# A change to a kernel

A Trainium2 kernel in raw Bass. Each change is traced through the code before it is run; then its result is given, and at the end why.

## The inputs

From the reference program:

~~~python
D_MODEL = 1024
BATCH = 1
SEQ = 256
DEPTH = 2
CHUNK = 64
N_A_LAYERS = DEPTH // 2
N_B_LAYERS = DEPTH - N_A_LAYERS
A_HEADS = 8
A_HEAD_K = 128
A_HEAD_V = 128
A_QK_WIDTH = A_HEADS * A_HEAD_K
A_V_WIDTH = A_HEADS * A_HEAD_V
A_CONV = 4
A_CONV_WIDTH = 2 * A_QK_WIDTH + A_V_WIDTH
A_IN_WIDTH = 2 * A_QK_WIDTH + 2 * A_V_WIDTH + 2 * A_HEADS
B_HEADS = 16
B_HEAD_DIM = 64
B_WIDTH = B_HEADS * B_HEAD_DIM
LEFT_CHUNKS = 8
BAND = (LEFT_CHUNKS + 1) * CHUNK
REL_CLIP = 256
FFN_DIM = 2816
FFN_CONV = 3
EPS = 1e-6
NEG_INF = -1e30
DEPTH_2 = 1
CTX_LEN = 256
GRID_W = 64
RET_HEADS = 4
RET_DK = 128
RET_DV = 128
RET_CHUNK = 128
RET_W = RET_HEADS * RET_DV
RET_SCALE = RET_DK ** -0.5
ATT_HEADS = 8
ATT_KV_HEADS = 2
ATT_GROUP = ATT_HEADS // ATT_KV_HEADS
ATT_HD = 64
ATT_W = ATT_HEADS * ATT_HD
ATT_SCALE = ATT_HD ** -0.5
Q_BLOCK = 128
MIX_W = RET_W + ATT_W
D_FF = 4 * D_MODEL
ROPE_BASE = 10000.0
RQ_OFF = 0
RK_OFF = RQ_OFF + RET_HEADS * RET_DK
RG_OFF = RV_OFF + RET_W
def setup_inputs(seed=0):
    out = dict(first_inputs(seed))
    for name, value in second_inputs(seed + 1).items():
        if name != "x":
            out[name + "_2"] = value
    return out
def setup_inputs(seed=0):
    import zlib
    import numpy as np
    out = dict(_drawn_inputs(seed))
    spreads = {}
    factors = {'a_out_norm': 4.377,
     'kv_norm': 8.0,
     'b_norm': 8.0,
     'b_rel_bias': 4.945,
     'f_norm': 2.922,
     'f_conv_b': 5.925,
     'final_norm': 2.784,
     'norm1_g_2': 8.0,
     'norm2_g_2': 8.0,
     'ret_gn_g_2': 8.0,
     'q_norm_g_2': 8.0,
     'k_norm_g_2': 8.0,
     'final_norm_g_2': 2.738}
    for name, (base, spread) in spreads.items():
        noise = np.random.default_rng([zlib.crc32(name.encode()), seed]).standard_normal(out[name].shape)
        drawn = base * np.exp(spread * noise) if base else spread * noise
        out[name] = jnp.asarray(drawn.astype(out[name].dtype))
    for name, factor in factors.items():
        out[name] = (out[name] * factor).astype(out[name].dtype)
    return out
~~~

## The kernel

This version passes the check below. Parts that the changes do not touch are left out, as marked.

~~~python
from contextlib import ExitStack, contextmanager
import numpy as np
import concourse.bass as bass
from concourse import mybir
F32 = mybir.dt.float32
F32R = mybir.dt.float32r
ALU = mybir.AluOpType
ACT = mybir.ActivationFunctionType
AX = mybir.AxisListType.X
P = 128
SEQ = 256
TT = SEQ // P
D = 1024
KD = D // P
# ... lines 15 to 30 left out
BLOCKS = {}
# ... lines 32 to 35 left out
    BLOCKS[_name] = (_n, _count)
# ... lines 37 to 43 left out
    for name, (b, count) in BLOCKS.items():
# ... lines 45 to 52 left out
BANK = {}
_e = 0
for _name, (_b, _count) in BLOCKS.items():
    BANK[_name] = _e
# ... lines 57 to 59 left out
MOD_TILES = 48
# ... lines 61 to 67 left out
COLS = {}
# ... lines 69 to 89 left out
STAGED = {}
_s = 0
for _name in ("qkv", "wo_a", "up0", "wo_b", "up1", "wo_c", "ff1"):
    STAGED[_name] = _s
    _s += BLOCKS[_name][1]
STAT = {n: i for i, n in enumerate(("f0", "kv", "f1", "ctx", "x2", "n1", "n2", "fin"))}
TURN = {n: i for i, n in enumerate(("a", "f0", "kv", "f1", "ctx", "n1", "n2"))}
SCALED = {n: i for i, n in enumerate(("a", "f0", "kv", "q", "f1", "ctx", "n1", "n2"))}
GAINED = {n: i for i, n in enumerate(("a", "f0", "kv", "q", "f1", "n2"))}
SHIFTED = {n: i for i, n in enumerate(("ctx", "n1"))}
READY = {}
_c = 0
for _name in SCALED:
    READY[_name] = _c
# ... lines 104 to 108 left out
OUT_UNITS = ((0, 1), (1, 1), (2, 1), (0, 0), (1, 0), (2, 0), (3, 1), (3, 0))
OUT_BANKS = (0, 2, 1, 3)
OUT_AHEAD = ((6, 7), (8,), (9,))
DOWN_TURN_BANKS = (4, 6, 5, 7)
RES = {"down0": 4, "down1": 8, "x2": 10, "ff2": 15, "fin": 16}
# ... lines 114 to 119 stand in the diff
LAST_TURN = {"f0": "wo_a", "f1": "wo_b"}
HALVES = (slice(0, 64), slice(64, 128))
DECAYS = (2, 3, 0, 1)
RET_BANKS = (0, 3, 0, 3)
RET_OUT = (2, 2, 2, 1)
# ... lines 125 to 135 left out
class Steps:
    def __init__(self, eng, sem):
        self.eng, self.sem, self.n, self.base = eng, sem, 0, 0
    def put(self, ins):
        ins.then_inc(self.sem, 1)
        self.n += 1
        return self.n
    def wait(self, n):
        self.eng.wait_ge(self.sem, self.base + n)
    def do(self, ins):
        self.wait(self.put(ins))
    @contextmanager
    def loop(self, i, turns, each):
        first = self.n
        self.base = i * each
        yield
# ... lines 152 to 159 stand in the diff
        between()
    n = (count - head) // 4
    tail = 4 if n == 1 or before_last else 0
    n -= tail // 4
    if n > 0:
        with eng.Fori(0, n) as i:
            if steps is None:
                for j in range(4):
                    body(i, head + j)
            else:
                with steps.loop(i, n, 4 * each):
                    for j in range(4):
                        body(i, head + j)
    for j in range(count - tail, count) if count > head else ():
        if before_last and j == count - 1:
            before_last()
        body(0, j)
def one(m):
    return bass.ds(m, 1)
def build(nc, a, out):
    with ExitStack() as ctx:
        def sb(name, shape, dt=F32, where=ctx):
            return where.enter_context(nc.sbuf_tensor(name, shape, dt))
        def sem(name):
            return ctx.enter_context(nc.semaphore(name))
# ... lines 185 to 189 left out
        xH = sb("xH", [P, KD, SEQ], F32R)
        xL = sb("xL", [P, KD, SEQ], F32R)
# ... lines 192 to 195 left out
        stage = sb("stage", [P, 2, 2, SEQ])
# ... lines 197 to 199 left out
        modc = sb("modc", [P, MOD_TILES, 2])
# ... lines 201 to 209 left out
        rdiag, rcol = rd[:, 0], rd[:, 1]
# ... lines 211 to 215 left out
        def place(kib, *names):
            with ExitStack() as s:
                if kib:
                    sb(f"pad_{names[0][0]}", [P, int(kib * 256)], where=s)
                return [sb(*n, where=s) for n in names]
        xn, xv, qk_t, rv, sg, aqkv, cakv = place(
            0, ("xn", [P, TT, D]), ("xv", [P, KD, SEQ]), ("qk_t", [P, TT, D]), ("rv", [P, TT, 512]), ("sg", [P, TT, 512]),
            ("aqkv", [P, TT, 768]), ("cakv", [P, TT, 256]))
        akT, dec, st_r, st_a, st_p = place(
            40, ("akT", [P, 512]), ("dec", [P, 4, TT, RET_H]), ("st_r", [P, 4, 8]), ("st_a", [P, TT, 2, 12]), ("st_p", [P, 3, 4]))
        yL, = place(22.1875, ("yL", [P, KD, SEQ], F32R))
        yH, = place(47.9375, ("yH", [P, KD, SEQ], F32R))
        row_f1, = place(43.75, ("row_f1", [P, D]))
        ctx_in, _, xcH, xcL, xvc, wt, tb, rows_c = place(
# ... lines 230 to 232 left out
        ckv, aqn, asq = place(0, ("ckv", [P, TT, D]), ("aqn", [P, TT, 10, ATT_D]), ("asq", [P, 12, ATT_D]))
        aqT, = place(43.75, ("aqT", [P, 4, SEQ]))
        rope, = place(56, ("rope", [P, TT, D]))
        rqT, rkT, sT01, o_r, kcn, rt = place(
            64.1875, ("rqT", [P, RET_H, SEQ]), ("rkT", [P, RET_H, SEQ]), ("sT01", [P, 2, 512]), ("o_r", [P, TT, RET_H, P]),
            ("kcn", [P, TT, 2, ATT_D]), ("rt", [P, 4, 10, 32]))
        s_fb, = place(81.1875, ("s_fb", [P, 2, RET_H, P]))
        sT3, = place(86.1875, ("sT3", [P, 512]))
        sT = (sT01[:, 0], sT01[:, 1], rd[:].rearrange("p a n -> p (a n)"), sT3[:])
        ap_, = place(8, ("ap_", [P, 2, TT, 512]))
        apT = [x[:].rearrange("p a b n -> p (a b) n") for x in (stage, cv)]
# ... lines 244 to 249 stand in the diff
            sb("pad_m", [P, 2 * TT * D], where=s)
            baw = sb("baw", [P, KD, 16], where=s)
            baH = sb("baH", [P, KD, 16], F32R, where=s)
            baL = sb("baL", [P, KD, 16], F32R, where=s)
# ... lines 254 to 266 left out
        sel = stage[:].rearrange("p a b n -> p (a b n)")[:, 0:7 * P].rearrange("p (k n) -> p k n", k=7)
        q_sq_rows = tok[:, :, 0:8].rearrange("p t h n -> p h t n")
        P_ = feat[:, 16:24, :].rearrange("p a (b c) -> p (a b) c", b=2)
        ctx_sq, = place(64.1875, ("ctx_sq", [P, TT, D]))
        modw2, = place(80.1875, ("modw2", [P, MOD_RING, D]))
# ... lines 272 to 287 left out
        ps = [ctx.enter_context(nc.psum_tensor(f"ps{b}", [P, 512], F32)) for b in range(8)]
# ... lines 289 to 305 left out
        unit_done = sem("unit_done")
        bank_free = sem("bank_free")
        unstaged = sem("unstaged")
# ... lines 309 to 318 left out
        x_bank = sem("x_bank")
        r_dve = sem("r_dve")
        r_pe = sem("r_pe")
        r_done = sem("r_done")
        tap_done = sem("tap_done")
# ... lines 324 to 329 stand in the diff
        hf_done = sem("hf_done")
        win_done = sem("win_done")
        x_hi = sem("x_hi")
        x_ready = sem("x_ready")
        res_done = sem("res_done")
# ... lines 335 to 425 left out
        def U(name):
            return 2 * BLOCKS[name][0]
# ... lines 428 to 444 left out
        def _(sp):
# ... lines 446 to 452 left out
            def feature_major(name, w, at):
                wk = w.rearrange("(k p) n -> p k n", p=P)
                def body(i, j):
# ... lines 456 to 458 left out
            def token_major(name, w, c0, order=None):
                wk = w.rearrange("(k p) n -> p k n", p=P)
                def body(i, j):
# ... lines 462 to 474 left out
            def rows_of(name, w):
                wk = w.rearrange("(k p) n -> k p n", p=P)
                def body(i, j):
# ... lines 478 to 504 left out
        def _(pe):
            mm = nc.tensor.matmul
            def three(o, l, r, first, last, check=False):
                mm(o, l[0], r[0], start=first, stop=False, skip_group_check=check)
                mm(o, l[0], r[1], start=False, stop=False, skip_group_check=check)
                return mm(o, l[1], r[0], start=False, stop=last, skip_group_check=check)
            def bank(name, i, j):
                e = BANK[name] + j
                if not (isinstance(i, int) and e < 4):
                    pe.wait_ge(bank_free, i * 4 + (e - 3))
                return ps[e % 4]
# ... lines 516 to 518 left out
            def row_scale(name):
                e = r_order.index(name)
                pe.wait_ge(bank_free, BANK[name])
                pe.wait_ge(r_dve, 2 * e + 2)
                mm(ps[(BANK[name] + 3) % 4][:, 0:SEQ], K_["ones"], rdiag[:], start=True, stop=True).then_inc(r_pe, 1)
            def first_block(b, name, x, n):
                if n == "a":
                    for f in range(2):
                        w = [y.rearrange("p (k n) -> p k n", k=KD) for y in w_unit(0, 8, U(name) + f)]
                        for k in range(KD):
                            if f == 0 and k % 2 == 0:
                                pe.wait_ge(x_ready, READY[n] + k // 2 + 1)
# ... lines 531 to 535 left out
                for k in range(KD):
                    if k == 3 and n in LAST_TURN:
                        pe.wait_ge(unstaged, STAGED[LAST_TURN[n]] + 4)
                        turn_pair(3, AUX + 3)
                    if k % 2 == 0:
                        pe.wait_ge(x_ready, READY[n] + k // 2 + 1)
# ... lines 542 to 546 left out
            def feature_major(name, x, between=None, n=None, ahead_of=None, before_last=None):
                def body(i, j):
# ... lines 549 to 581 left out
            def token_major(name, x, after=None, needs=None, halves=(0, 1)):
                def body(i, j):
# ... lines 584 to 587 left out
            def last_products(count, acc):
# ... lines 589 to 594 left out
                for j in tiles:
                    w[j] = w_unit(0, 4, U("ff2") + j)
                    pe.wait_ge(a_lo, ACTS["ff2"] + j + 1)
# ... lines 598 to 606 left out
            def down(name, count, between=None):
                acc = [ps[AUX + 2 * t + c] for t in range(TT) for c in range(2)]
                def body(i, j):
# ... lines 610 to 612 left out
                    for t in range(TT):
                        for c in range(2):
                            if first and name == "ff2":
                                pe.wait_ge(bank_free, BANK["ff1"] + FF2_TILES // 2 - 3 + 2 * t + c)
# ... lines 617 to 646 left out
            def turn_added(name, j):
                for b in {0: (), 1: (0,), 2: (1,), 3: (2,) if name in LAST_TURN.values() else (2, 3)}[j]:
                    pe.wait_ge(unstaged, STAGED[name] + b + 1)
# ... lines 650 to 658 left out
            def ready(n):
                pe.wait_ge(x_ready, READY[n] + 4)
            def gate_sums():
                pe.wait_ge(g_dve, 4)
                pe.wait_ge(bank_free, BANK["qkv"] + 9)
# ... lines 664 to 732 left out
            def delta_pe():
# ... lines 734 to 747 left out
                for e, l in enumerate(LEVELS):
# ... lines 749 to 757 left out
                    for g in range(4):
                        if e == 0 and g == 0:
                            pe.wait_ge(bank_free, BANK["z"] + 4)
# ... lines 761 to 819 left out
            def band_scores(i):
                pe.wait_ge(bank_free, BANK["q"] + i // 2 + 1)
# ... lines 822 to 837 left out
            def band_y(i):
                pe.wait_ge(bank_free, BANK["v"] + i // 2 + 1)
# ... lines 840 to 887 left out
            def ret_turn(part):
                pe.wait_ge(y_rows, part + 1)
# ... lines 890 to 905 left out
            def win_pe(X, C, Z):
                bw = BANK["win"]
                def weights(u, k):
                    return [y.rearrange("p (k n) -> p k n", k=k) for y in w_unit(0, 8, U("win") + u)]
# ... lines 910 to 1012 left out
                for u in (0, 1):
                    pe.wait_ge(x_ready, READY["n1"] + 2 * u + 2)
                    narrow(3, u, X).then_inc(unit_done, 1)
                for u in (2, 3):
                    wide((0, 3), u, X, 1 if u == 2 else None).then_inc(unit_done, 1)
                for u in (4, 5):
                    wide((1, 2), u, C)
                    wide((0, 3), u, X).then_inc(unit_done, 1)
                for u in range(6, 10):
                    wide((1, 2), u, X, 3 if u == 6 else None).then_inc(unit_done, 1)
                for u in range(10, 14):
                    wide((0, 3), u, C, 5 if u == 10 else None)
                    wide((1, 2), u, X, 7 if u == 10 else None).then_inc(unit_done, 1)
# ... lines 1026 to 1030 left out
                wide((0, 3), 14, X, 9).then_inc(unit_done, 1)
                states()
                att_turn(0)
                wide((0, 3), 15, X).then_inc(unit_done, 1)
# ... lines 1035 to 1038 left out
                wide((0, 3), 16, X, rows=(1,)).then_inc(unit_done, 1)
# ... lines 1040 to 1042 left out
                wide((0, 3), 17, X).then_inc(unit_done, 1)
                pe.wait_ge(m_tact, 1)
                narrow(1, 18, X).then_inc(unit_done, 1)
                att_turn(1)
                narrow(1, 19, X).then_inc(unit_done, 1)
# ... lines 1048 to 1055 left out
                narrow(1, 20, X, (1,)).then_inc(unit_done, 1)
# ... lines 1057 to 1068 left out
                narrow(1, 21, X, (1,)).then_inc(unit_done, 1)
# ... lines 1070 to 1081 left out
            X, Y = [xH, xL], [yH, yL]
            X, Y = [xH, xL], [yH, yL]
# ... lines 1084 to 1110 left out
            band_out(X)
            feature_major("up1", Y, n="f1")
            def context_turned():
                pe.wait_ge(bank_free, BANK["win"])
                turn_rows("ctx", ctx_in, 0)
            down("down1", F_TILES, between=context_turned)
            ready("ctx")
            win_pe(X, [xcH, xcL], [zH, zL])
            def mixer_out(x):
# ... lines 1120 to 1130 left out
                for part, tiles in ((0, (2, 3)), (1, (0, 1))):
                    pe.wait_ge(y_ready, RET_Y + part + 1)
# ... lines 1133 to 1135 left out
                for u in range(4, 8):
# ... lines 1137 to 1139 left out
                    if u >= 5:
                        pair = u - 5
                        pe.wait_ge(unstaged, STAGED["wo_c"] + pair + 1)
                        turn_pair(pair, AUX + pair)
            def shifted_up():
                def weights(i, c):
                    return [y.rearrange("p (k n) -> p k n", k=KD) for y in w_unit(i, 8, c)]
                def tile(o, w, k):
                    mm(o[:, 0:SEQ + 2], w[0][:, k], nH[:, k, 0:SEQ + 2], start=k == 0, stop=False, skip_group_check=True)
                    mm(o[:, 0:SEQ], w[0][:, k], nL[:, k], start=False, stop=False, skip_group_check=True)
# ... lines 1150 to 1155 stand in the diff
                    if isinstance(i, int) and j == 0:
                        w = [weights(i, U("ff1") + f) for f in range(2)]
                        for k in range(KD):
                            if k == 3:
                                pe.wait_ge(unstaged, STAGED["wo_c"] + 4)
                                turn_pair(3, AUX + 3)
                            if k % 2 == 0:
                                pe.wait_ge(x_ready, READY["n2"] + k // 2 + 1)
# ... lines 1164 to 1167 left out
                    else:
                        for f in range(2):
                            w = weights(i, U("ff1") + 2 * j + f)
                            for k in range(KD):
                                last = tile(o[f], w, k)
# ... lines 1173 to 1179 stand in the diff
        @block.scalar
        def _(act):
            st = Steps(act, act_s)
            fn = nc.scalar.activation
            def hi(i, per, c):
# ... lines 1185 to 1190 left out
            def ahead(i, c):
                hi(i, 8, c + SPLIT)
                hi(i, 8, c + SPLIT + 1)
            def blocks(name, evacuate, after=None):
                def body(i, j):
                    act.wait_ge(unit_done, i * 8 + (U(name) + 2 * j + 2))
                    evacuate(i, j, ps[(BANK[name] + j) % 4]).then_inc(bank_free, 1)
                    ahead(i, U(name) + 2 * j)
                    if after:
                        after(i, j)
                turns(act, BLOCKS[name][1], body)
            def turned_pair(n, turn, b, bank, gain, oH):
                act.wait_ge(x_ready, READY[n])
                act.wait_ge(turned, 4 * TURN[turn] + b + 1)
                for k in (2 * b, 2 * b + 1):
                    last = fn(oH[:, k], ps[bank][:, (k % 2) * SEQ:(k % 2 + 1) * SEQ], ACT.Identity, scale=gain(k))
                last.then_inc(x_bank, 1)
            def added(name, n, gain, done=(2, 4, 6, 8)):
                def part(j):
                    act.wait_ge(unstaged, STAGED[name] + j + 1)
# ... lines 1211 to 1215 left out
                for j in range(4):
# ... lines 1217 to 1222 left out
                    act.wait_ge(unstaged, STAGED[name] + j - 1)
# ... lines 1224 to 1235 left out
            def projected(name):
                def part(j):
                    act.wait_ge(unstaged, STAGED[name] + j + 1)
# ... lines 1239 to 1245 left out
                for j in range(4):
# ... lines 1247 to 1251 left out
                    if j < 3:
                        act.wait_ge(unit_done, U(name) + OUT_DONE[j])
                        act.wait_ge(unstaged, STAGED[name] + j - 1)
# ... lines 1255 to 1266 left out
            def staging(name, func=ACT.Copy, after=None, before=None, before_last=None, unrolled=False):
                def body(i, j):
# ... lines 1269 to 1272 left out
                    if not (isinstance(i, int) and n < 2):
                        act.wait_ge(unstaged, i * 4 + (n - 1))
                    b = ps[(BANK[name] + j) % 4]
                    fn(stage[:, n % 2].rearrange("p a b -> p (a b)"), b[:], func).then_inc(bank_free, 1)
# ... lines 1277 to 1286 left out
            def made(name, m):
                if name == "ff2":
                    act.wait_ge(unstaged, STAGED["ff1"] + m // 2 + 1)
                else:
                    act.wait_ge(prod_done, PRODS[name] + m + 1)
            def first_tiles(name):
                def parts():
                    made(name, SPLIT - 1)
                    for m in range(SPLIT):
                        fn(aH[:, m], act_a[:, m], ACT.Copy).then_inc(a_hi, 1)
                return parts
            def down(name, count, context=None):
                def part(i, j):
# ... lines 1300 to 1303 left out
                def body(i, j):
# ... lines 1305 to 1321 left out
            def scaled(n, turn, gain, bias, oH, xv=xv, banks=(4, 5, 6, 7)):
                if READY[n]:
                    act.wait_ge(x_ready, READY[n])
# ... lines 1325 to 1332 left out
                for b in range(4):
                    if b < 2:
# ... lines 1335 to 1338 left out
                        st.wait(s)
# ... lines 1340 to 1405 left out
            def delta_act():
# ... lines 1407 to 1410 left out
                def banks(first, bank, o):
                    for hb in range(2):
                        act.wait_ge(scan_pe, first + hb)
                        cp(o(4 * hb), ps[bank + hb][:].rearrange("p (a b) -> p a b", a=4)).then_inc(scan_act, 1)
# ... lines 1415 to 1449 left out
            def band_hi(i):
                act.wait_ge(y_pe, BAND_Y + i + 1)
                cp(xH[:, i], ps[ATT_PAIR[i % 2][1]][:, 256:512]).then_inc(y_hi, 1)
            def values_and_band():
# ... lines 1454 to 1460 left out
                act.wait_ge(bank_free, BANK["v"])
                st.wait(st.n)
# ... lines 1463 to 1480 left out
            def win_act():
# ... lines 1482 to 1489 left out
                def out(bank, o):
                    cp(o, ps[bank][:]).then_inc(bank_free, 1)
                def out2(bank, o):
                    cp(o, ps[bank][:].rearrange("p (t n) -> p t n", t=TT)).then_inc(bank_free, 1)
# ... lines 1494 to 1526 left out
                def ret_turned(n, bank, o):
                    act.wait_ge(m_turn, n)
                    cp(o[:, 0:2].rearrange("p a b -> p (a b)"), ps[bank][:]).then_inc(m_tact, 1)
                junk = rope[:].rearrange("p t (n c) -> p (t n) c", c=P)
                def ret_stats(step):
                    if step == "sum":
                        act.wait_ge(m_od, 2)
                    else:
                        act.wait_ge(gn_dve, 1 if step == "square" else 2)
# ... lines 1536 to 1545 left out
                def ret_hi(part):
                    act.wait_ge(y_pe, RET_Y + part + 1)
                    n = DECAYS[2 * part]
                    cp(zH[:, n:n + 2].rearrange("p a b -> p (a b)"), ps[RET_TURNED[part]][:]).then_inc(y_hi, 1)
# ... lines 1550 to 1656 left out
            def silu_a(i, j):
                n = STAGED["qkv"] + j
                act.wait_ge(unstaged, i * 4 + (n + 1))
                fn(feat[:, bass.ds((i * 4 + j) * 2, 2)], cv[:, n % 2], ACT.Silu).then_inc(silu_done, 1)
            def input_block(j):
# ... lines 1662 to 1669 left out
                if j >= 2:
                    act.wait_ge(unstaged, j - 1)
                cp(stage[:, j % 2].rearrange("p a b -> p (a b)"), b[:]).then_inc(bank_free, 1)
# ... lines 1673 to 1686 left out
            def ffn(l):
# ... lines 1688 to 1692 left out
                def silu(i, j):
                    act.wait_ge(unstaged, i * 4 + (STAGED[up] + j + 1))
                    o = cv[:, (STAGED[up] + j) % 2, 0]
                    fn(o, o, ACT.Silu).then_inc(silu_done, 1)
                def body(i, j):
                    ahead(i, U(up) + 2 * j)
                    n, m = STAGED[up] + j, i * 4 + j
                    act.wait_ge(bank_free, i * 4 + (BANK[up] + j + 1))
                    if not (isinstance(i, int) and j < 2):
                        act.wait_ge(prod_done, i * 4 + (PRODS[down_] + j - 1))
                    for f in range(2):
                        c = m + f * F_TILES
                        fn(cv[:, n % 2, f], stage[:, n % 2, f], ACT.Identity,
                           scale=cols[:, one(COLS[wname][0] + (F_TAPS - 1) * 2 * F_TILES + c)],
                           bias=cols[:, one(COLS[f"f_bias{l}"][0] + c)]).then_inc(tap_done, 1)
                    if not (isinstance(i, int) and j == 0):
                        silu(i, j - 1)
                turns(act, BLOCKS[up][1], body, between=context_squares if l == 1 else None, before_last=first_tiles(down_))
                silu(0, F_TILES - 1)
                down(down_, F_TILES, None if l == 0 else lambda: scaled(
                    "ctx", "ctx", lambda k: gs1[:, k, 1:2], lambda k: modc[:, k, 1:2], xcH, xvd, banks=(0, 1, 2, 3)))
            ffn(0)
            def part(c):
# ... lines 1716 to 1721 left out
            part(0)
            scaled("kv", "kv", lambda k: col("kv_norm", k), no, x2H, banks=DOWN_TURN_BANKS)
            part(1)
            for j in (2, 3):
                hi(0, 4, U("k") + j)
            scaled("q", "kv", lambda k: col("b_norm", k), no, xH, banks=DOWN_TURN_BANKS)
            for j in range(4):
                ahead(0, U("k") + 2 * j)
            act.wait_ge(pool_s, 1)
            st.put(fn(st_b[:, 0, 2, 0:1], mhalf[:, 0:1], ACT.Exp))
            for j in range(4):
                ahead(0, U("q") + 2 * j)
# ... lines 1734 to 1744 left out
                            q.then_inc(sq_done, 1)
            two_norms(0)
            two_norms(1)
            for j in (2, 3):
                hi(0, 4, U("win") + j)
# ... lines 1750 to 1764 stand in the diff
                act.wait_ge(res_done, RES["x2"] + n + 1)
                q = fn(xn[:, t, c], h[:, t, c], ACT.Square, scale=D ** -0.5, accum_out=sqp[:, t, k:k + 1])
                if n >= 2:
                    q.then_inc(sq_done, 1)
            act.wait_ge(fin_pool, 1)
            act.wait_ge(rstd_done, STAT["fin"] + 1)
            fn(hf[:, 0, 0:512], hf[:, 0, 0:512], ACT.Identity, scale=rstd[:, 0:1]).then_inc(fin_act, 1)
            act.wait_ge(fin_pool, 2)
            act.wait_ge(rstd_done, STAT["fin"] + 2)
            fn(hf[:, 1, 0:512], hf[:, 1, 0:512], ACT.Identity, scale=rstd[:, 1:2]).then_inc(fin_act, 1)
# ... lines 1775 to 1777 left out
        def _(pool):
# ... lines 1779 to 1822 left out
            for g in range(4):
                part = slice(4 * g, 4 * g + 4)
                ptt(AT[:, part], AT[:, part], four_of(cst[:, CONSTS["upT"][0]:CONSTS["upT"][0] + P]), ALU.add).then_inc(arg_pool, 1)
# ... lines 1826 to 1829 left out
            pool.wait_ge(unstaged, 12)
# ... lines 1831 to 1842 left out
            pool.wait_ge(bank_free, BANK["z"] + 4)
# ... lines 1844 to 1856 left out
            pool.wait_ge(unstaged, STAGED["wo_a"] + 4)
# ... lines 1858 to 1899 left out
            for part in range(2):
                c = slice(DECAYS[2 * part] * P, (DECAYS[2 * part] + 2) * P)
                x = rows_c[:, c].unsqueeze(1).broadcast_to([P, TT, 2 * P])
                ptt(sg[:, :, c], sg[:, :, c], x, ALU.mult).then_inc(sg_pool, 1)
            pool.wait_ge(pw_in, 8)
            inverse_root(st_r[:, 3, 4:8], st_r[:, 2, 4:8]).then_inc(pw_out, 1)
# ... lines 1906 to 1912 stand in the diff
            gate_load(1, gate1)
            pool.wait_ge(unstaged, STAGED["wo_c"] + 4)
            pool.dma_start(rows_f[:], a["rows_c"][:, 1664:2688].partition_broadcast(P).rearrange("p a n -> p (a n)")).then_inc(final_in, 16)
            pool.wait_ge(final_in, 16)
            for t in range(TT):
# ... lines 1918 to 1923 left out
        def _(dve):
# ... lines 1925 to 1927 left out
            stt = nc.vector.scalar_tensor_tensor
            def bc(x, n):
                return x.unsqueeze(2).broadcast_to([x.shape[0], x.shape[1], n])
            def rep(x, n):
                return x.unsqueeze(1).broadcast_to([x.shape[0], n, x.shape[1]])
            def four(x):
                return x.rearrange("p (a b) -> p a b", a=4)
            def rest(o, x, hi):
                return tt(o, x, hi.bitcast(F32), ALU.subtract)
# ... lines 1937 to 1941 left out
            def ahead(i, c):
                lo(i, 8, c + SPLIT)
                lo(i, 8, c + SPLIT + 1)
            def mod_sums(n):
                for _ in range(n):
# ... lines 1947 to 1953 left out
                    nc.vector.tensor_tensor_reduce(o, w, (gate1, gate2)[v][:], 1.0, 0.0, ALU.mult, ALU.add,
                                                   modc[:, m, v:v + 1]).then_inc(mod_used, 1)
            mod_at = [(m, v) for m in range(MOD_TILES) for v in range(mod_products(m))[::-1]]
            def blocks(name, before=None, each=0, before_last=None, after=None, between=None):
                def body(i, j):
# ... lines 1959 to 1964 left out
            def free(name, i, j):
                dve.wait_ge(bank_free, i * 4 + (BANK[name] + j + 1))
# ... lines 1967 to 1975 left out
            def turned_pair(n, b, bank, gain, oH, oL):
# ... lines 1977 to 1980 left out
                last.then_inc(x_ready, 1)
            def scaled(n, turn, gain, bias, oH, oL, xv=xv, banks=(4, 5, 6, 7)):
# ... lines 1983 to 1986 left out
                dve.wait_ge(x_ready, READY[n])
                e = SHIFTED[n]
                for b in range(4):
# ... lines 1990 to 1995 left out
                    rest(oL[:, 2 * b:2 * b + 2], xv[:, 2 * b:2 * b + 2], oH[:, 2 * b:2 * b + 2]).then_inc(x_ready, 1)
            def first_tiles(name):
                def parts():
                    for m in range(SPLIT):
                        dve.wait_ge(a_hi, ACTS[name] + m + 1)
                        rest(aL[:, m], act_a[:, m], aH[:, m]).then_inc(a_lo, 1)
                return parts
            def down(name, count, context=None):
                def body(i, j):
# ... lines 2005 to 2025 left out
                for c in range(2):
                    for t in range(TT):
# ... lines 2028 to 2031 left out
                        else:
                            dve.wait_ge(unit_done, U(name) + count)
# ... lines 2034 to 2043 left out
            def residual(name, gate):
                for j in range(4):
# ... lines 2046 to 2060 left out
                    st.wait(st.n)
                    free(name, 0, j)
                    tt(hc, hc, s, ALU.add).then_inc(unstaged, 1)
# ... lines 2064 to 2070 left out
            def added(name, n, gain, after=None):
                for j in range(4):
# ... lines 2073 to 2076 left out
                    tt(hc, hc, stage[:, (STAGED[name] + j) % 2], ALU.add).then_inc(unstaged, 1)
# ... lines 2078 to 2098 left out
            def row_scale(name):
                e = r_order.index(name)
                dve.wait_ge(r_pe, e + 1)
                nc.vector.tensor_copy(rcol[:], ps[(BANK[name] + 3) % 4][:, 0:SEQ]).then_inc(r_done, 1)
# ... lines 2103 to 2125 left out
            def gates_log(ba, v):
# ... lines 2127 to 2136 left out
                stt(v(10), v(1), -1.0, rep(sm[:, 14, 0:8], TT), ALU.mult, ALU.mult).then_inc(g_dve, 1)
# ... lines 2138 to 2140 left out
            def gate_sums():
                dve.wait_ge(g_sum, 1)
                st.do(nc.vector.tensor_copy(sm[:, 16, 0:16], ps[0][:, 0:16]))
                tt(sm[:, 18, 0:8], ps[0][:, 16:24], sm[:, 16, 0:8], ALU.subtract).then_inc(g_dve, 1)
                for g in range(4):
                    q4 = slice(4 * g, 4 * g + 4)
                    dve.wait_ge(row_pe, g + 1)
                    tt(AT[:, q4], four(ps[AUX + g][:]), bc(gc[:, q4], P), ALU.subtract).then_inc(diff_dve, 1)
                    dve.wait_ge(diff_dve, g + 1)
                    tt(U_[:, q4], rep(K_["low"], 4), AT[:, q4], ALU.subtract).then_inc(arg_dve, 1)
            def delta_front():
                def key_sums(half):
# ... lines 2153 to 2158 left out
                    st.wait(st.n)
# ... lines 2160 to 2220 left out
            def delta():
# ... lines 2222 to 2269 left out
                stt(r32[:, 0, 0:8], r32[:, 0, 0:8], 1.0 / HK, q_floor[:, 0:8], ALU.mult, ALU.add).then_inc(pw_in, 1)
# ... lines 2271 to 2280 left out
                def low(t, groups):
                    for g in groups:
                        dve.wait_ge(y_hi, 2 * t + g + 1)
                        c = slice(t * P, (t + 1) * P)
                        rest(xL[:, 4 * g:4 * g + 4, c], four(ps[OUT_BANK[t][g]][:]), xH[:, 4 * g:4 * g + 4, c]).then_inc(y_ready, 1)
# ... lines 2286 to 2301 left out
                st.wait(st.n)
                dve.wait_ge(o_sq, 3)
                stt(r32[:, 0, 8:16], r32[:, 0, 8:16], 1.0 / HK, q_floor[:, 8:16], ALU.mult, ALU.add).then_inc(pw_in, 1)
# ... lines 2305 to 2307 left out
            def values_and_band():
                def maxima(i):
# ... lines 2310 to 2320 left out
                    st.wait(st.n)
# ... lines 2322 to 2333 left out
                def low(i):
                    dve.wait_ge(y_hi, BAND_Y + i + 1)
                    rest(xL[:, i], ps[ATT_PAIR[i % 2][1]][:, 256:512], xH[:, i]).then_inc(y_ready, 1)
# ... lines 2337 to 2355 left out
            def win_dve():
# ... lines 2357 to 2362 left out
                def key_squares():
                    dve.wait_ge(bank_free, bw + 2)
                    for t in range(TT):
# ... lines 2366 to 2370 left out
                        st.put(last) if t == 0 else last.then_inc(pw_in, 1)
# ... lines 2372 to 2395 left out
                def query_rows(t):
# ... lines 2397 to 2408 left out
                    st.wait(st.n)
# ... lines 2410 to 2416 left out
                def rotate(first, t, count):
# ... lines 2418 to 2427 left out
                    dve.wait_ge(m_rope, count)
# ... lines 2429 to 2433 left out
                def maxima(p, t):
# ... lines 2435 to 2438 left out
                    st.wait(st.n)
# ... lines 2440 to 2460 left out
                def ret_turned(n, bank, o):
                    dve.wait_ge(m_turn, n)
                    nc.vector.tensor_copy(o[:, 2:4].rearrange("p a b -> p (a b)"), ps[bank][:]).then_inc(m_tdve, 1)
                def ret_weights(x):
# ... lines 2465 to 2467 left out
                    stt(sT[n], ps[RET_BANKS[x]][:], HK ** -0.5, sT[n], ALU.mult, ALU.mult).then_inc(m_sd, 1)
                def ret_out(x):
# ... lines 2470 to 2475 left out
                    st.wait(st.n)
# ... lines 2477 to 2521 left out
                def ret_lo(part):
                    n = DECAYS[2 * part]
                    dve.wait_ge(y_hi, RET_Y + part + 1)
# ... lines 2525 to 2628 left out
            def modulation():
# ... lines 2630 to 2632 left out
                st.wait(st.n)
                st.put(stt(gs1[:], modc[:, 8:16], 1.0, bc(col("norm1", 0, 8), 2), ALU.add, ALU.mult))
            def modulation_rest():
                dve.wait_ge(mod_used, mod_before(40))
                tt(gate_cols[:, 0], modc[:, 16:24, 0], col("b_mod", 16, 8), ALU.add).then_inc(gate_dve, 1)
                st.do(tt(modc[:, 24:40, 0], modc[:, 24:40, 0], col("b_mod", 24, 16), ALU.add))
                st.put(stt(gs2[:], modc[:, 32:40, 0], 1.0, col("norm2", 0, 8), ALU.add, ALU.mult))
            def last_gate():
                dve.wait_ge(mod_used, mod_before(MOD_TILES))
                tt(gate_cols[:, 1], modc[:, 40:48, 0], col("b_mod", 40, 8), ALU.add).then_inc(gate_dve, 1)
            def convolve(j):
                marks = [0, 0]
                for d in range(1, A_TAPS):
                    for f in range(2):
# ... lines 2647 to 2650 left out
                        else:
                            st.wait(marks[f])
                        c = stt(o[:, d:], x[:, 0:SEQ - d], cols[:, w:w + 1], o[:, d:], ALU.mult, ALU.add)
                        if d == A_TAPS - 1 and f == 1:
                            c.then_inc(unstaged, 1)
# ... lines 2656 to 2682 left out
            def ffn(l):
# ... lines 2684 to 2689 left out
                def body(i, j):
# ... lines 2691 to 2696 left out
                    dve.wait_ge(unstaged, i * 4 + (n - 1))
# ... lines 2698 to 2701 left out
                    dve.wait_ge(bank_free, i * 4 + (BANK[up] + j + 1))
                    marks = [0, 0]
                    for d in range(1, F_TAPS):
                        for f in range(2):
# ... lines 2706 to 2709 left out
                            else:
                                st.wait(marks[f])
                            c = stt(o[:, d:], x[:, 0:SEQ - d], w, o[:, d:], ALU.mult, ALU.add)
                            if d == F_TAPS - 1 and f == 1:
                                c.then_inc(unstaged, 1)
# ... lines 2715 to 2720 left out
                turns(dve, BLOCKS[up][1], body, st, 2 * F_TAPS - 3, between=(lambda: mod_sums(2)) if l == 1 else None,
                      before_last=first_tiles(f"down{l}"))
# ... lines 2723 to 2736 left out
            def key_tiles(i, j):
                dve.wait_ge(unit_done, U("k") + 2 * j + 2)
                tt(kT[:, 2 * j:2 * j + 2], ps[(BANK["k"] + j) % 4][:].rearrange("p (f n) -> p f n", f=2), rep(rcol[:], 2),
                   ALU.mult).then_inc(bank_free, 1)
            def query_tiles(i, j):
                dve.wait_ge(unit_done, U("q") + 2 * j + 2)
                if j == 0:
                    dve.wait_ge(bank_free, BANK["q"])
                stt(qT[:, 2 * j:2 * j + 2], ps[(BANK["q"] + j) % 4][:].rearrange("p (f n) -> p f n", f=2), BH ** -0.5,
                    rep(rcol[:], 2), ALU.mult, ALU.mult).then_inc(bank_free, 1)
            blocks("k", key_tiles, after=lambda j: query_pair(2 + j) if j < 2 else mod_sums(2))
            for j in range(BLOCKS["q"][1]):
                query_tiles(0, j)
                if j < 3:
                    ahead(0, U("q") + 2 * j)
# ... lines 2752 to 2759 left out
            st.put(stt(q4[:, 0], sqp[:, :, 0], EPS, sqp[:, :, 1], ALU.add, ALU.add))
            st.do(tt(q4[:, 1], sqf[:, :, 0], sqf[:, :, 1], ALU.add))
            stt(q4[:, 1], q4[:, 0], EPS, q4[:, 1], ALU.mult, ALU.add).then_inc(ms_done, 2)
# ... lines 2763 to 2767 left out
            scaled("n1", "n1", lambda k: gs1[:, k, 0:1], lambda k: modc[:, k, 0:1], xH, xL)
# ... lines 2769 to 2771 left out
            residual("wo_c", gate2)
            lo(0, 8, U("wo_c") + 6 + SPLIT)
            turned_pair("n2", 3, AUX + 3, lambda k: gs2[:, k:k + 1], nH[:, :, 0:SEQ], nL)
            mean_square("n2", 4)
            lo(0, 8, U("wo_c") + 7 + SPLIT)
# ... lines 2777 to 2788 stand in the diff
                for f in range(2):
                    nc.vector.tensor_reduce(shift_out[:, n % 2, f:f + 1], b[f][:, SEQ:SEQ + 2], AX, ALU.add)
                for f in range(2):
                    last = tt(stage[:, n % 2, f], b[f][:, 0:SEQ], rcol[:], ALU.mult)
                last.then_inc(bank_free, 1)
# ... lines 2794 to 2800 stand in the diff
                    n = b.shape[1]
                    k = slice(c0 // P, (c0 + n) // P)
                    hc = h[:, t, c0:c0 + n]
                    x = b.rearrange("p (a b) -> p a b", b=P)
                    st.do(tt(x, x, by_tiles(gate)[:, k], ALU.mult))
                    tt(hc, hc, b, ALU.add).then_inc(res_done, 1)
                def final_rows(t, c):
                    return stt(hf[:, t, c], h[:, t, c], rstd[:, t:t + 1], rows_f[:, c], ALU.mult, ALU.mult)
# ... lines 2809 to 2817 left out
                stt(msq[:, 0:1], sqp[:, 0, 0:1], EPS, sqp[:, 0, 1:2], ALU.add, ALU.add).then_inc(ms_done, 1)
                dve.wait_ge(unit_done, U("ff2") + FF2_TILES)
                added(ps[0][:, 0:256], 1, 768)
                dve.wait_ge(final_in, 16)
                dve.wait_ge(res_done, RES["ff2"])
                dve.wait_ge(rstd_done, STAT["fin"] + 1)
                final_rows(0, slice(512, D)).then_inc(fin_rows, 1)
                dve.wait_ge(sq_done, 2 * STAT["fin"] + 2)
                st.do(stt(q4[:, 0, 1:2], sqp[:, 1, 0:1], EPS, sqp[:, 1, 1:2], ALU.add, ALU.add))
# ... lines 2827 to 2829 left out
                final_rows(1, slice(512, D)).then_inc(res_done, 1)
            down("ff2", FF2_TILES)
# ... lines 2832 to 2889 left out
~~~

## The check

Each version is built for the chip and then run in the instruction-level simulator with its race detector on. The run must end, and the outputs must be finite and agree with the reference within bounds. A version can fail by a data race, a semaphore race, a deadlock, NaN or inf, wrong values, a read of memory that it has not written, or a refusal by the build. The simulator fills memory that was never written with NaN and refuses most reads of bytes that still belong to an earlier tile.

## Change 1, to the kernel above

~~~diff
--- before.py
+++ after.py
@@ -114,6 +114,7 @@
 PRODS = {"down0": 0, "down1": 22}
 ACTS = {"down0": 0, "down1": 22, "ff2": 44}
 AUX = 4
+SHIFTED_UP = 7
 TOK_HEAD = [(16, 0), (20, 0), (16, 1), (20, 1), (8, 0), (12, 0)]
 TOK_BANK = (4, 5, 6, 7, 1, 2)
 OUT_BANK = ((2, 3), (6, 7))
@@ -152,8 +153,8 @@
         assert self.n - first == each, (self.n - first, each)
         self.base = 0
         self.n = first + turns * each
-def turns(eng, count, body, steps=None, each=0, between=None, before_last=None):
-    head = count % 4 or 4
+def turns(eng, count, body, steps=None, each=0, between=None, before_last=None, head=None):
+    head = head or count % 4 or 4
     for j in range(head):
         body(0, j)
     if between:
@@ -244,6 +245,7 @@
         hf, = place(16, ("hf", [P, TT, D]))
         xvd, = place(48, ("xvd", [P, KD, SEQ]))
         nH, nL, shift_out = place(56.1875, ("nH", [P, KD, 320], F32R), ("nL", [P, KD, SEQ], F32R), ("shift_out", [P, 2, 2]))
+        mt, = place(47.9375, ("mt", [P, KD, SEQ]))
         zL, = place(0, ("zL", [P, KD, SEQ], F32R))
         zH = yH
         with ExitStack() as s:
@@ -324,6 +326,9 @@
         half_done = sem("half_done")
         shift_hi = sem("shift_hi")
         relu_done = sem("relu_done")
+        mt_rows = sem("mt_rows")
+        mt_hi = sem("mt_hi")
+        mt_ready = sem("mt_ready")
         fin_rows = sem("fin_rows")
         fin_act = sem("fin_act")
         fin_pool = sem("fin_pool")
@@ -1150,6 +1155,9 @@
                     return mm(o[:, 0:SEQ + 2], w[1][:, k], nH[:, k, 0:SEQ + 2], start=False, stop=k == KD - 1,
                               skip_group_check=True)
                 def body(i, j):
+                    if j >= SHIFTED_UP:
+                        modulated(i, j)
+                        return
                     if j == 3:
                         pe.wait_ge(r_done, r_order.index("ff1") + 1)
                     o = (bank("ff1", i, j), ps[AUX + (BANK["ff1"] + j) % 4])
@@ -1173,7 +1181,17 @@
                             last.then_inc(unit_done, 1)
                     if isinstance(i, int) and j == 1:
                         row_scale("ff1")
-                turns(pe, BLOCKS["ff1"][1], body)
+                def modulated(i, j):
+                    if j == SHIFTED_UP:
+                        pe.wait_ge(mt_ready, 2)
+                    b = bank("ff1", i, j)
+                    for f in range(2):
+                        w = weights(i, U("ff1") + 2 * j + f)
+                        for k in range(KD):
+                            last = three(b[:, f * SEQ:(f + 1) * SEQ], [y[:, k] for y in w], [y[:, k] for y in X],
+                                         k == 0, k == KD - 1)
+                        last.then_inc(unit_done, 1)
+                turns(pe, BLOCKS["ff1"][1], body, head=8)
             mixer_out([zH, zL])
             shifted_up()
             down("ff2", FF2_TILES)
@@ -1750,15 +1768,29 @@
             scaled("n1", "n1", lambda k: gs1[:, k, 0:1], lambda k: modc[:, k, 0:1], xH)
             win_act()
             projected("wo_c")
+            def modulated_hi(part):
+                act.wait_ge(mt_rows, part + 1)
+                for k in range(4 * part, 4 * part + 4):
+                    last = fn(xH[:, k], mt[:, k], ACT.Identity, bias=modc[:, 24 + k, 0:1])
+                last.then_inc(mt_hi, 1)
             def rectified(i, j):
+                n = STAGED["ff1"] + j
+                if j >= SHIFTED_UP:
+                    act.wait_ge(unit_done, i * 8 + (U("ff1") + 2 * j + 2))
+                    act.wait_ge(unstaged, i * 4 + (n - 1))
+                    fn(stage[:, n % 2].rearrange("p a b -> p (a b)"), ps[(BANK["ff1"] + j) % 4][:],
+                       ACT.Relu).then_inc(bank_free, 1)
+                    ahead(i, U("ff1") + 2 * j)
+                    return
                 ahead(i, U("ff1") + 2 * j)
-                n = STAGED["ff1"] + j
+                if j in (3, 4):
+                    modulated_hi(j - 3)
                 act.wait_ge(bank_free, i * 4 + (BANK["ff1"] + j + 1))
                 for f in range(2):
                     s = stage[:, n % 2, f]
                     last = fn(s, s, ACT.Relu, bias=shift_out[:, n % 2, f:f + 1])
                 last.then_inc(relu_done, 1)
-            turns(act, BLOCKS["ff1"][1], rectified, before_last=first_tiles("ff2"))
+            turns(act, BLOCKS["ff1"][1], rectified, before_last=first_tiles("ff2"), head=8)
             down("ff2", FF2_TILES)
             for n, (t, k, c) in enumerate(((0, 0, slice(0, 512)), (1, 0, slice(0, 512)), (0, 1, slice(512, D)),
                                            (1, 1, slice(512, 768)), (1, 2, slice(768, D)))):
@@ -1906,7 +1938,7 @@
             norm("n2")
             pool.wait_ge(m_o, RET_H)
             for m in (40, 41, 42):
-                pool.wait_ge(relu_done, 3 * (m - 39))
+                pool.wait_ge(bank_free, BANK["ff1"] + 3 * (m - 39))
                 mod_fetch(64, m + 1)
             mod_fetch(64, MOD_TILES)
             gate_store(1)
@@ -2777,12 +2809,33 @@
             scale_diagonal("n2")
             ahead(0, U("ff1"))
             row_scale("ff1")
+            mt_sum = {}
+            def rows_sum(part):
+                c = slice(4 * part, 4 * part + 4)
+                dve.wait_ge(x_ready, READY["n2"] + 2 * part + 2)
+                mt_sum[part] = st.put(tt(mt[:, c], nH[:, c, 0:SEQ].bitcast(F32), nL[:, c].bitcast(F32), ALU.add))
+            def rows_scaled(part):
+                c = slice(4 * part, 4 * part + 4)
+                st.wait(mt_sum[part])
+                tt(mt[:, c], mt[:, c], rep(rcol[:], 4), ALU.mult).then_inc(mt_rows, 1)
+            def modulated_lo(part):
+                dve.wait_ge(mt_hi, part + 1)
+                for k in range(4 * part, 4 * part + 4):
+                    last = stt(xL[:, k], mt[:, k], modc[:, 24 + k, 0:1], xH[:, k].bitcast(F32), ALU.add, ALU.subtract)
+                last.then_inc(mt_ready, 1)
             def square(i, j):
-                dve.wait_ge(relu_done, i * 4 + (j + 1))
+                if j < SHIFTED_UP:
+                    dve.wait_ge(relu_done, j + 1)
+                if j >= SHIFTED_UP - 1:
+                    dve.wait_ge(bank_free, i * 4 + (BANK["ff1"] + j + 1))
                 s = stage[:, (STAGED["ff1"] + j) % 2]
                 tt(act_a[:, bass.ds((i * 4 + j) * 2, 2)], s, s, ALU.mult).then_inc(unstaged, 1)
             def up_scaled(i, j):
                 n = STAGED["ff1"] + j
+                if j >= SHIFTED_UP:
+                    ahead(i, U("ff1") + 2 * j)
+                    square(i, j - 1)
+                    return
                 dve.wait_ge(unit_done, i * 8 + (U("ff1") + 2 * j + 2))
                 dve.wait_ge(unstaged, i * 4 + (n - 1))
                 b = [ps[x + (BANK["ff1"] + j) % 4] for x in (0, AUX)]
@@ -2794,7 +2847,13 @@
                 if not (isinstance(i, int) and j == 0):
                     ahead(i, U("ff1") + 2 * j)
                     square(i, j - 1)
-            turns(dve, BLOCKS["ff1"][1], up_scaled, st, 0, before_last=first_tiles("ff2"))
+                if j in (1, 2):
+                    rows_sum(j - 1)
+                if j in (2, 3):
+                    rows_scaled(j - 2)
+                if j in (4, 5):
+                    modulated_lo(j - 4)
+            turns(dve, BLOCKS["ff1"][1], up_scaled, st, 0, before_last=first_tiles("ff2"), head=8)
             square(0, BLOCKS["ff1"][1] - 1)
             def last_sums(gate):
                 def added(b, t, c0):
~~~

### Trace

1. The hunks in order.
- New constant `SHIFTED_UP = 7`.
- `turns` gains a `head` argument.
- `mt` [P,8,256] F32 is placed at 47.9375 KiB.
- Semaphores `mt_rows`, `mt_hi` and `mt_ready` are added.
- PE: ff1 blocks 7 and up go to `modulated`, which reads `X` = xH, xL and writes one bank per block; `head=8`.
- ACT: `modulated_hi` writes xH; `rectified` for j >= 7 moves PSUM to `stage` with Relu and increments `bank_free`; `head=8`.
- Pool: `relu_done` waits become `bank_free` waits.
- DVE: `rows_sum`, `rows_scaled`, `modulated_lo`, new waits in `square`, a short path in `up_scaled`, `head=8`.

2. Loop counts. D_FF = 4096 gives 32 tiles, so ff1 has 16 blocks. On PE, n = (16-8)//4 = 2 and tail 0: head 0..7, then Fori(0,2) over j = 8..11, covering blocks 8..15. ACT and DVE have `before_last`: n = 2, tail 4, n = 1: head 0..7, Fori(0,1) for 8..11, tail 12..15 with i = 0. Every block is visited once on each engine. A one-trip Fori is new here on ACT and DVE; nothing printed makes it illegal. On DVE, `steps.loop(i, 1, 0)` asserts that no step is put in the loop. For j >= 8 only `ahead` and `square` run, and `square` puts none in `st`. The puts at j = 1, 2 are in the head, where `base` is 0.

3. Does `mt` destroy live data? It occupies 47.9375..55.9375 KiB, exactly yH, and `zH = yH` is the operand of `mixer_out`. nH begins at 56.1875. The first write is `rows_sum(0)` at DVE j = 1, after `dve.wait_ge(unit_done, i * 8 + (U("ff1") + 2 * j + 2))`, four ff1 units. PE issues those after all of `mixer_out`, and the Trainium skill's TensorE page says that matmuls start and end in program order, so zH's reads are over. xvd (48..56) belongs to the earlier context stage. Some placements are left out, and they cannot be judged here.

4. Are xH and xL free? Their printed PE readers end in `win_pe`, before `mixer_out`. ACT writes xH after `mt_rows`, hence after the same unit wait; DVE writes xL after `mt_hi`. That closes.

5. The chain of `mt`. DVE j = 1: `rows_sum(0)` waits `x_ready` READY+2, reads nH and nL, and puts a step. j = 2: `rows_sum(1)` waits READY+4, then `rows_scaled(0)` does `st.wait(mt_sum[0])`, so the in-place read is ordered by a semaphore. The Vector page warns that the DRAIN alone is not enough, and this wait answers it. j = 3: `rows_scaled(1)`. ACT j = 3 waits `mt_rows` 1 and j = 4 waits 2. DVE j = 4 and j = 5 wait `mt_hi` 1 and 2 before reading `mt` and xH; that also covers DVE's own scaled rows through ACT. PE j = 7 waits `mt_ready` 2, which implies xH as well as xL.

6. Can this chain lock? ACT j = 3 needs DVE j = 2, whose `square(1)` needs `relu_done` 2 from ACT j = 1. DVE j = 3 needs `relu_done` 3 from ACT j = 2. ACT j = 4 needs DVE j = 3. DVE j = 4 needs `relu_done` 4 from ACT j = 3 and `mt_hi` 1 from the same visit. DVE j = 5 needs `relu_done` 5 and `mt_hi` 2 from ACT j = 4. PE blocks 0..5 need no wait on `mt_rows`, `mt_hi` or `mt_ready`. No cycle.

7. Values. nH+nL is the gs2-scaled turned row and rcol the per-token rstd along the free axis, so `mt` is the normalised row with its scale. The bias `modc[:, 24 + k, 0:1]` is the shift: `modulation_rest` adds b_mod to 24:40 and takes 32:40 for gs2. xL = (mt + shift) - xH is the remainder. The F32R operands go through bitcasts of equal width, and the scalar operands are [P,1]. `three` over k then gives the complete pre-activation, so Relu without rcol or shift_out is right.

8. PSUM in `modulated`. Group f = 0 stops before f = 1 starts in the same bank, so the `first_mm` bit clear harms no open group, as the PSUM page describes. For block 7, `bank` waits for block 3's release; for block 11 it waits BANK+8, the release of block 7 by ACT. The AUX banks are last read by DVE block 6; `down("ff2")` still waits BANK+13 to BANK+16, and `bank_free` still gains 16.

9. Can `bank_free` be met by the wrong increment, now that two engines raise it in ff1? DVE makes the first seven, ACT the other nine. ACT j = 6 waits BANK+7, reached only after DVE block 6, and ACT's first own increment is j = 7, later in its queue. So the increments are totally ordered. Pool's thresholds 3, 6 and 9 are then unambiguous, and its old `relu_done` 9 would have been unreachable with seven increments, so the replacement is needed. The new wait only paces `mod_fetch`; its body is left out.

10. `stage` slots. ACT j = 7 writes the slot of block 5 after `unstaged` >= STAGED+6, the mark of `square(5)`, done in DVE j = 6. ACT j = 8 needs `square(6)`, done in DVE j = 7. `square(6)` waits `relu_done` 7 and BANK+7; `square(7)` in the loop waits BANK+8, ACT's evacuation of block 7; `square(15)` waits BANK+16. Slot parity holds, since i*4 is even. No unwritten read.

11. Weight splitting. ACT j >= 7 calls `ahead` after evacuation, the same order as `blocks`. DVE j >= 7 calls `ahead` without its own `unit_done` wait. Could a low half overwrite weights still in use? The low half subtracts the high half, which ACT writes for the same unit only after `unit_done` for block j; so the high half it needs comes after the completion DVE formerly waited for. The bodies of `hi` and `lo` are left out. For deadlock: DVE j = 7 waits on ACT j = 7, which needs PE block 7 and `square(5)`. With SPLIT of at least 2, PE block 7's units were split by visit 6 or earlier, and block 8's by visit 7. No cycle.

12. `first_tiles("ff2")` still runs before j = 15 on ACT and DVE. ACT's part needs only early `unstaged` marks, and DVE's needs `a_hi` from that part, so it closes.

13. Weighing. No printed line gives a fault. The riskiest access is the write of `mt` over zH, closed by the `unit_done` wait in `up_scaled(1)`; next comes the two-engine `bank_free`, closed by ACT's wait for BANK+7. What remains is unseen placements in the `mt` range and the one-trip loop. The forecast is that the version passes.

Verdict before the run: it passes the check (chance of passing: 82 in 100).

### Result

The version passed the check.

## Why change 1 passed

A near version deadlocked:

~~~text
DeadlockException: Deadlock detected!
simulate(): machine quiescent with 17 timeline(s) still parked — deadlock:
  core 0 I-11377: parked on SemWait { wait: SyncWait { sync_type: semaphore, id: 161, ant_name: Some("mod_in0"), wait_mode: sem_ge_imm, wait_value: Some(240), wait_reg: None }, receive_overhead_ns: 7 }
  core 0 I-11573: parked on SemWait { wait: SyncWait { sync_type: semaphore, id: 120, ant_name: Some("lo_done"), wait_mode: sem_ge_reg, wait_value: None, wait_reg: Some("SP_tmp_753") }, receive_overhead_ns: 0 }
[cut]
~~~

From that version to this one:

~~~diff
--- before.py
+++ after.py
@@ -1939,5 +1939,5 @@
             pool.wait_ge(m_o, RET_H)
             for m in (40, 41, 42):
-                pool.wait_ge(relu_done, 3 * (m - 39))
+                pool.wait_ge(bank_free, BANK["ff1"] + 3 * (m - 39))
                 mod_fetch(64, m + 1)
             mod_fetch(64, MOD_TILES)
~~~

The riskiest place is Pool's pacing of `mod_fetch`. Before the change every ff1 block raised `relu_done`. In this version `rectified` returns early for `j >= SHIFTED_UP`, so only blocks 0 to 6 raise it: seven increments.

The near version kept `pool.wait_ge(relu_done, 3 * (m - 39))`, which asks for 3, 6 and 9 at m = 40, 41 and 42. Nine is never reached, so Pool stops before `mod_fetch(64, 43)` and everything behind it. This counting rule comes from the code.

The message shows a waiter on `mod_in0` at 240 (I-11377). It is likely a consumer of a modulation row that Pool never fetched. The wait on `lo_done` (I-11573), through an SP register, is likely downstream, with the weight supply held up behind a stalled engine. Pool's own wait is not in the printed part of the message.

The passing line is `pool.wait_ge(bank_free, BANK["ff1"] + 3 * (m - 39))`. `bank_free` rises once per ff1 block: seven times from DVE and nine from ACT, sixteen in all, so thresholds 3, 6 and 9 are all met. The two producers do not mix, because ACT at j = 6 waits for `BANK["ff1"] + 7` before its first own increment at j = 7.

On a chip. No chip run of this version is shown, and a pass in the simulator leaves that open.

The trace in hindsight. The forecast was right. Step 9 decided it: it counted seven `relu_done` increments, called the old threshold 9 unreachable, and ordered the two producers of `bank_free`. The near version's deadlock fits that count.

Step 11 rested on the left-out bodies of `hi` and `lo` and on a guess, "With SPLIT of at least 2". Step 12 rested on an unprinted SPLIT as well, and step 3 left some placements open. The run settles, for the simulator, the doubts about the one-trip loop and about unseen placements in the `mt` range. Step 13 named the write of `mt` over zH as riskiest; the near version broke instead at the Pool wait that step 9 had closed.

To carry over. When some blocks of a loop take a new path that skips a semaphore increment, recount that semaphore's total and compare it with every wait on it, including waits on other engines that use it only for pacing.
